# A change to a kernel

A Trainium2 kernel in raw Bass. Each change is traced through the code before it is run; then its result is given, and at the end why.

## The inputs

From the reference program:

~~~python
D_MODEL = 1024
BATCH = 1
SEQ = 256
DEPTH = 1
DEC_BATCH = 1
DEC_SEQ = 64
PAST_LEN = 512
CHUNK = 64
N_META = 16
Q_BLOCK = 128
M_HEADS = 4
M_DK = D_MODEL // M_HEADS
M_DV = D_MODEL // M_HEADS
M_QK = M_HEADS * M_DK
M_V = M_HEADS * M_DV
CONV_W = 4
A_HEADS = 8
NOPE_DIM = 128
ROPE_DIM = 64
V_HEAD = 128
Q_LORA = 3 * D_MODEL // 8
KV_LORA = D_MODEL // 4
ROPE_THETA = 10000.0
ATTN_SCALE = (NOPE_DIM + ROPE_DIM) ** -0.5
N_EXPERTS = 32
TOP_K = 4
D_FF = D_MODEL
SWIGLU_LIMIT = 7.0
SWIGLU_ALPHA = 1.702
MOE_BLOCK = 128
EPS = 1e-6
IN_SIZES = (2 * M_QK, M_V, M_V, M_HEADS, M_HEADS, Q_LORA, KV_LORA, ROPE_DIM, D_MODEL, D_MODEL)
IN_SPLITS = tuple(int(s) for s in np.cumsum(IN_SIZES)[:-1])
D_IN = int(sum(IN_SIZES))
kernel_name = 'hybrid_mlstm_mla_moe_stream_step'
~~~

The reference program's inputs, by name, type and shape:

~~~text
x_prompt: float32 [1, 256, 1024]
x_sample: float32 [1, 64, 1024]
cache_kv_latent: float32 [1, 1, 512, 256]
cache_k_rope: float32 [1, 1, 512, 64]
state_mlstm_C: float32 [1, 1, 4, 256, 256]
state_mlstm_n: float32 [1, 1, 4, 256]
state_mlstm_m: float32 [1, 1, 4]
state_conv: float32 [1, 1, 3, 2048]
meta_tokens: float32 [16, 1024]
g_mix_norm: float32 [1, 1024]
w_in: float32 [1, 1024, 6856]
b_if: float32 [1, 8]
w_conv: float32 [1, 4, 2048]
b_conv: float32 [1, 2048]
g_mh_norm: float32 [1, 1024]
w_proj_a: float32 [1, 1024, 1024]
g_q_norm: float32 [1, 384]
g_kv_norm: float32 [1, 256]
w_uq: float32 [1, 384, 1536]
w_uk: float32 [1, 256, 8, 128]
w_uv: float32 [1, 256, 8, 128]
w_proj_b: float32 [1, 1024, 1024]
w_out: float32 [1, 1024, 1024]
g_ffn_norm: float32 [1, 1024]
w_router: float32 [1, 1024, 32]
b_router: float32 [1, 32]
w_gate_up: float32 [1, 32, 1024, 2048]
b_gate_up: float32 [1, 32, 2048]
w_down: float32 [1, 32, 1024, 1024]
b_down: float32 [1, 32, 1024]
g_final_norm: float32 [1024]
~~~

## The kernel

This version passes the check below. Parts that the changes do not touch are left out, as marked.

~~~python
import concourse.bass as bass
import numpy as np
from concourse import mybir
from contextlib import ExitStack
F32 = mybir.dt.float32
I32 = mybir.dt.int32
U32 = mybir.dt.uint32
ALU = mybir.AluOpType
ACT = mybir.ActivationFunctionType
AX = mybir.AxisListType
D = 1024
KD = D // 128
TS, TM, TX = 64, 16, 256
TP = TM + TX
NT = TS + TP
PAST = 512
ROWS = [(0, 128), (128, 128), (256, NT - 256)]
CHUNKS = [(0, 64), (64, 16)] + [(80 + 64 * c, 64) for c in range(4)]
# ... lines 19 to 21 left out
NE, TOPK, BLK = 32, 4, 64
MAXB = NE + NT * TOPK // BLK
NB1 = MAXB + 2
SCALE = float(np.float32((NOPE + ROPE) ** -0.5))
EPS = 1e-6
LIMIT, ALPHA = 7.0, 1.702
NEG = -1e30
CONST_AT = {}
_at = 0
for _name, _n in [("ident", 128), ("ones", 128), ("below", 128), ("cos", NT), ("sin", NT), ("swap", 64),
                  ("mask", NT), ("sel", 4 * 128), ("expert", NE), ("block", NB1), ("lane", 1),
# ... lines 33 to 36 left out
def constants():
    c = np.zeros((128, CONST_N), np.float32)
    def put(name, a):
        o, n = CONST_AT[name]
        c[:a.shape[0], o:o + n] = a
    put("ident", np.eye(128))
    put("ones", np.ones((128, 128)))
    put("below", np.triu(np.ones((128, 128)), 1))
    half = ROPE // 2
    pos = np.concatenate([TM + PAST + np.arange(TS), np.arange(TP)]).astype(np.float32)
    freq = np.float32(10000.0) ** (-np.arange(half, dtype=np.float32) / np.float32(half))
    ang = (pos[None, :] * freq[:, None].astype(np.float32)).astype(np.float32)
    put("cos", np.concatenate([np.cos(ang), np.cos(ang)]))
    put("sin", np.concatenate([-np.sin(ang), np.sin(ang)]))
    put("swap", np.roll(np.eye(ROPE), half, axis=0))
# ... lines 52 to 58 stand in the diff
    put("sel", sel.reshape(4, 512))
    put("expert", np.tile(np.arange(NE), (128, 1)))
    put("block", np.tile(np.arange(NB1), (128, 1)))
    p = np.arange(128)[:, None]
    put("lane", p % 32)
    put("slot", np.tile(np.arange(BLK), (128, 1)))
    put("thr", np.tile(np.array([-1] + [BLK * n for n in range(1, 6)]), (128, 1)))
    first = np.repeat([c0 for c0, _ in ROWS], TOPK)[None, :]
    put("tok4", TOPK * (first + p - NT))
    put("pad", np.concatenate([TOPK * NT + p % BLK, 2 * (TOPK * NT + p % BLK) + p // BLK,
                               np.where(p % BLK, 2 * NT, NT - 1)], axis=1))
# ... lines 70 to 73 left out
SLOT = 4096
UPSLOT, DNSLOT = [4, 5, 3, 0], [1, 2]
def by_chunk(pair, h, src):
    return [(pair[:, TS * h:TS * h + TS], src[:, 0:TS]),
            (pair[:, 2 * TS + TM * h:2 * TS + TM * h + TM], src[:, TS:TS + TM]),
            (pair[:, 2 * (TS + TM):2 * NT].rearrange("p (c h t) -> p c h t", c=4, h=2)[:, :, h, :],
             src[:, TS + TM:NT].rearrange("p (c t) -> p c t", c=4))]
FILL_AT = {"q": 0, "ql": 1, 0: 2, 3: 3, 5: 4, 6: 5}
FILL_MLA = [("qk", n) for n in range(1, 16)] + [("v", n) for n in range(8)]
def mla_fill(hp, at):
    n = 6 * hp + FILL_AT[at] if at in FILL_AT else len(FILL_MLA)
    return FILL_MLA[n] if n < len(FILL_MLA) else None
def mlstm_fill(c, s):
    if c < 2:
# ... lines 88 to 93 stand in the diff
    j += [("cq", 0), ("igfr",), ("cq", 1), ("cq", 2)]
    j += [("ckv", 0), ("ckv", 1)] + [("cacheT", t) for t in range(4)] + [("ssq",), ("ssk",), ("krs",)]
    j += [("qk", 0)]
    for hp in range(4):
# ... lines 98 to 100 left out
        if hp == 0:
            j += [("kvrow", t) for t in range(4)] + [("cols",)]
        j += [mla_fill(hp, "q")] + [("qrs", hp, h) for h in (0, 1)] + [("ql", hp, i) for i in range(4)]
        j += [mla_fill(hp, "ql")]
        for n in range(8):
# ... lines 106 to 109 left out
            if n >= 2:
                j += [("ol", hp, n - 2)]
            if 1 <= n <= 6:
                j += [("pT", hp, n - 1, p) for p in range(2 if n == 1 else 1)]
# ... lines 114 to 126 stand in the diff
        if c:
            j += [("hT", c - 1)]
    j += [("hT", 5), ("g", 0), ("g", 1)]
    for n in range(8):
# ... lines 131 to 141 left out
def build(nc, i, o, x_rows_dram, y_rows_dram):
    with ExitStack() as ctx:
        def sb(name, shape, dt=F32):
            return ctx.enter_context(nc.sbuf_tensor(name, shape, dt))
        def sem(name):
            return ctx.enter_context(nc.semaphore(name))
        ring = sb("ring", [128, 6 * SLOT])
        r_xt = sb("r_xt", [128, KD * NT])
        r_o = sb("r_o", [128, KD * NT])
        r_kv = sb("r_kv", [128, 3968])
        r_qk = sb("r_qk", [128, 16 * (NT + 3)])
        r_v = sb("r_v", [128, KD * NT])
        r_c = sb("r_c", [128, 4112])
        const = sb("const", [128, CONST_N])
        bgu = sb("bgu", [128, 512])
        vec_rows = sb("vec_rows", [128, 128])
        conv_rows = sb("conv_rows", [48, 128])
        vec = sb("vec", [128, 112])
        convst = sb("convst", [128, 3, 16])
        b_router_b = sb("b_router_b", [128, NE])
        u_pad = sb("u_pad", [128, 2, NT + 6])
        sig = sb("sig", [128, 2, NT + 3])
        tail = sb("tail", [128, 2, 3, 16])
        tailrow = sb("tailrow", [96, 128])
        ss = sb("ss", [128, 16])
# ... lines 167 to 174 stand in the diff
        def cst(name, rows=128):
            at, n = CONST_AT[name]
            return const[0:rows, at:at + n]
        def r3(ap, a):
            return ap.rearrange("p (a b) -> p a b", a=a)
        ident = cst("ident")
        scratch = ring[:, 4 * SLOT:6 * SLOT]
        x_rows = r3(scratch[:, 0:3072], 3)
        xn_rows = r3(scratch[:, 3072:6144], 3)
        bd_rows = r_v[0:NE, 0:1024]
        xT = r3(r_xt[:, :], KD)
        qk = r3(r_qk[:, :], 16)
        vT = r3(r_v[:, :], KD)
        oT = r3(ring[:, 3 * SLOT:3 * SLOT + KD * NT], KD)
# ... lines 189 to 194 left out
        sq = r3(r_v[:, 0:5 * NT], 5)
        w_if = r3(r_qk[:, 4880:4880 + 512], KD)
        kr_raw = r_v[0:64, 5 * NT:6 * NT]
        kr_tmp = r_v[0:64, 6 * NT:7 * NT]
# ... lines 199 to 213 stand in the diff
        qx = r3(scratch[0:64, 2688:3360], 2)
        olat = scratch[:, 3360:4704].rearrange("p (r h t) -> p r h t", r=2, h=2)
        prob = r3(scratch[:, 4704:5856], 2)
        pT = scratch[:, 5856:7136].rearrange("p (b k q) -> p b k q", b=2, k=5)
        ukT = scratch[:, 7136:7648].rearrange("p (h r) -> p h r", h=2)
        qtmp = scratch[0:64, 7648:7984]
        cache_row = r3(r_c[:, 0:1280], 4)
        cache_lat = r3(r_c[:, 1280:2304], 2)
        cache_kr = r_c[0:64, 2304:2816]
        ovT = r3(r_o[:, :], KD)
        mixed = r3(r_kv[:, 0:KD * NT], KD)
        x1 = r3(r_c[:, 0:3072], 3)
# ... lines 226 to 231 left out
        def small(n, rows=128):
# ... lines 233 to 235 left out
            return r_qk[0:rows, a:a + n]
# ... lines 237 to 279 left out
        def up_w(k):
            at = UPSLOT[k // 2] * SLOT + 2 * D * (k % 2)
            return ring[:, at:at + 2 * D]
        def y_turn(t, r):
            n = 3 * r + t
            at = 4 * SLOT + D * n if n < 8 else 3 * SLOT + D * (n - 8)
            return ring[0:ROWS[t][1], at:at + D]
        def dn_w(j):
            at = DNSLOT[j // 2] * SLOT + 2 * D * (j % 2)
            return ring[:, at:at + 2 * D].rearrange("p (h f) -> p h f", h=2)
# ... lines 290 to 292 left out
        bank_full = [sem(f"bank_full{b}") for b in range(8)]
        bank_free = [sem(f"bank_free{b}") for b in range(8)]
        def bank(name):
            return banks[JOB[name] % 8]
        def filled(eng, *name):
            n = JOB[name]
            eng.wait_ge(bank_full[n % 8], n // 8 + 1)
        def taken(eng, *name):
            n = JOB[name]
            eng.wait_ge(bank_free[n % 8], n // 8 + 1)
        ld_const, ld_vec, ld_mem, ld_late, ld_ident, ld_bgu = map(sem, (
            "ld_const", "ld_vec", "ld_mem", "ld_late", "ld_ident", "ld_bgu"))
        ld_x = [sem(f"ld_rows{t}") for t in range(3)]
        ld_cache, ld_x1, ld_C, stored_kv = sem("ld_cache"), sem("ld_x1"), sem("ld_C"), sem("stored_kv")
        slot_in = [sem(f"slot_in{n}") for n in range(4)]
        up_in = [sem(f"up_in{n}") for n in range(8)]
        dn_in = [sem(f"dn_in{n}") for n in range(4)]
        (rms_v, rms_s, xn_ready, cq_ready, kv_ready, kr_ready, low_v, low_s, conv_done, sig_ready, qk_ready,
         tail_done, pad_set, ones_set, n_set, lg_d, lg_a, gates_x, gates4, wprev_ready, e_ready, q_scaled, hs_v, hs_s,
         hn_ready, q_ready, pmax, pnorm, mix_a, x1_ss, x1_v, x1_s, x2_ready, chosen_set, gate_x, gate_e, moe_tab,
         stored, stored_c) = map(sem, (
             "rms_v", "rms_s", "xn_ready", "cq_ready", "kv_ready", "kr_ready", "low_v", "low_s", "conv_done",
             "sig_ready", "qk_ready", "tail_done", "pad_set", "ones_set", "n_set", "lg_d", "lg_a", "gates_x", "gates4",
# ... lines 316 to 322 stand in the diff
             "m_dve", "m_pick", "m_turn", "m_hidT", "fin_v", "fin_ss", "fin_s", "fin_out", "all_out"))
        m_rows_in, m_read = sem("m_rows_in"), sem("m_read")
        x_sent, yrow_free = sem("x_sent"), sem("yrow_free")
        nblkT_set, cmpT_set, gates_norm, tab_d, idx_set, table_clear, be_set, idx_now = map(sem, (
            "nblkT_set", "cmpT_set", "gates_norm", "tab_d", "idx_set", "table_clear", "be_set",
            "idx_now"))
        bd_full, bd_free, pool_goes = sem("bd_full"), sem("bd_free"), sem("pool_goes")
        fin_y = [sem(f"fin_y{n}") for n in range(12)]
        fin_sum = sem("fin_sum")
        dve_step, act_step = sem("dve_step"), sem("act_step")
# ... lines 333 to 338 left out
        for n in range(4):
            in_at[f"qk{n}"] = (512 * n, 512)
# ... lines 341 to 346 left out
        for name, p in PANELS:
            if name in in_at:
                at, n = in_at[name]
                PV[name] = r3(pslot(p, 8 * n), 8)
                loads[name] = [(PV[name], w_in[:, :, at:at + n])]
# ... lines 352 to 373 left out
        def _(sp):
# ... lines 375 to 380 left out
            def panel(name):
                slot = dict(PANELS)[name]
                for dst, src in loads[name]:
                    sp.dma_start(dst, src).then_inc(slot_in[slot], 16)
# ... lines 385 to 498 left out
        def _(pe):
            def begin(*name):
                n = JOB[name]
                if n >= 8:
                    pe.wait_ge(bank_free[n % 8], n // 8)
                return banks[n % 8]
            def end(ins, *name):
                ins.then_inc(bank_full[JOB[name] % 8], 1)
            def group(out, pairs, **kw):
                for n, (l, r) in enumerate(pairs):
                    ins = pe.matmul(out, l, r, start=(n == 0), stop=(n == len(pairs) - 1), **kw)
                return ins
            def turn(out, src):
                return pe.transpose(out, src, ident[0:src.shape[0], 0:src.shape[0]])
# ... lines 513 to 534 left out
            pe.wait_ge(w_if_set, 3)
            b = begin("igfr")
            for k in range(KD):
                for row, w in ((0, w_if[:, k, :]), (64, PV["kv"][:, k, 256:320])):
                    ins = pe.matmul(b[row:row + 64, 0:NT], w, xT[:, k, :], start=(k == 0), stop=(k == KD - 1),
                                    skip_group_check=True)
# ... lines 541 to 568 left out
            def keys_turned():
# ... lines 570 to 578 left out
                for c, (c0, m) in enumerate(CHUNKS):
                    for q, row in enumerate((R_A, R_DN, R_WK)):
                        at = 12 * c + 4 * q
                        ins = turn(b[0:m, at:at + 4], row[:, c0:c0 + m])
                end(ins, "cols")
            def values_out(hp):
                for c in range(6):
                    taken(pe, "ol", hp, c)
                for h in (0, 1):
                    b = begin("ov", hp, h)
                    at = 128 * (2 * hp + h)
# ... lines 590 to 592 left out
            for hp in range(4):
                b = begin("ukT", hp)
                for h in (0, 1):
                    for r in (0, 1):
                        at = 128 * (2 * hp + h)
# ... lines 598 to 601 left out
                for h in (0, 1):
                    at = 192 * (2 * (hp % 2) + h)
# ... lines 604 to 642 left out
                def turn_probs(hp, c):
# ... lines 644 to 646 left out
                    for p in range(sizes[-1][0] + 1):
                        b = begin("pT", hp, c, p)
                        for pp, k, n, _ in sizes:
                            if pp == p:
                                ins = turn(b[0:n, 128 * (k % 4):128 * (k % 4) + 2 * m], pr[:, 128 * k:128 * k + n])
                        end(ins, "pT", hp, c, p)
                def attend(hp, c):
                    u, m, sizes = 6 * hp + c, CHUNKS[c][1], key_tiles(c)
                    pt = pT[:, u % 2, :, :]
                    for p in range(sizes[-1][0] + 1):
                        taken(pe, "pT", hp, c, p)
                    b = begin("ol", hp, c)
                    for r in (0, 1):
                        ins = group(b[:, 128 * r:128 * r + 2 * m],
                                    [(row[0:n, 128 * r:128 * r + 128], pt[0:n, k, 0:2 * m]) for _, k, n, row in sizes])
                    end(ins, "ol", hp, c)
# ... lines 663 to 669 left out
                    if 1 <= c <= 6:
                        turn_probs(hp, c - 1)
                    fill(mla_fill(hp, c))
            values_out(3)
# ... lines 674 to 682 stand in the diff
            for n in range(8):
                taken(pe, "v", n)
            pe.wait_ge(qk_ready, 16)
            for hp in range(4):
                for h in (0, 1):
                    taken(pe, "ov", hp, h)
            def heads_turned(c):
# ... lines 690 to 698 stand in the diff
                for s in range(2):
                    b = begin("krow", c, s)
                    for k in range(4):
                        ins = turn(b[0:m, 128 * k:128 * k + 128], qk[:, 8 + 4 * s + k, q0:q0 + m])
                    end(ins, "krow", c, s)
                for s in range(2):
                    b = begin("vrow", c, s)
                    for k in range(4):
# ... lines 707 to 715 stand in the diff
                taken(pe, "s", c)
                for s in range(2):
                    taken(pe, "krow", c, s)
                    taken(pe, "vrow", c, s)
                if c == 0:
                    pe.wait_ge(ones_set, 1)
                    pe.wait_ge(ld_C, 16)
                    pe.wait_ge(n_set, 1)
# ... lines 724 to 741 stand in the diff
                    for n in range(8):
                        taken(pe, "upd", c, n)
                    b = begin("nT", c)
                    end(turn(b[0:8, 0:128], C[:, :, 256]), "nT", c)
# ... lines 746 to 750 left out
            for c in range(6):
                taken(pe, "hT", c)
# ... lines 753 to 757 left out
            def out_half(t, s):
                c0, m = ROWS[t]
                panel_here(pe, f"wo{s}")
                b = begin("out", t, s)
                end(group(b[0:m, :], [(mixed[:, k, c0:c0 + m], PV[f"wo{s}"][:, k, :]) for k in range(8)]), "out", t, s)
            def x2_turned(t):
                m = ROWS[t][1]
                pe.wait_ge(x2_ready, t + 1)
                for s in range(2):
                    b = begin("x2T", t, s)
                    for k in range(4):
                        ins = turn(b[:, m * k:m * k + m], x2[0:m, t, 128 * (4 * s + k):128 * (4 * s + k) + 128])
                    end(ins, "x2T", t, s)
# ... lines 771 to 785 left out
            def count(t):
                n = ROWS[t][1]
                pe.wait_ge(chosen_set, t + 1)
                pe.matmul(pos[:, NE * t:NE * t + NE], cst("below")[0:n, :], chosen[0:n, t, :], start=(t == 0), stop=True,
                          skip_group_check=True)
                ins = pe.matmul(pos[:, NE * (t + 1):4 * NE].rearrange("p (a e) -> p a e", e=NE), cst("ones")[0:n, :],
                                chosen[0:n, t:t + 1, :].broadcast_to([n, 3 - t, NE]), start=(t == 0), stop=(t == 2),
                                skip_group_check=True)
# ... lines 794 to 812 left out
            pairs = [(inslot[0:m, 4 * t + k, :], spread[0:m, 4 * t + k, :]) for t, (_, m) in enumerate(ROWS)
                     for k in range(4)]
            b = begin("tab")
            for n, (l, r) in enumerate(pairs):
                for half_ in range(2):
                    ins = pe.matmul(b[BLK * half_:BLK * half_ + BLK, 0:NB1], l, r, start=(n == 0), stop=(n == len(pairs) - 1),
                                    skip_group_check=True)
# ... lines 820 to 846 left out
            def bias(b):
# ... lines 848 to 923 left out
        def _(act):
            steps = [0]
            def step(ins):
                steps[0] += 1
                ins.then_inc(act_step, 1)
                act.wait_ge(act_step, steps[0])
            def take(ins, *name):
                n = JOB[name]
                ins.then_inc(bank_free[n % 8], 1)
                act.wait_ge(bank_free[n % 8], n // 8 + 1)
            def signal(ins, s, v):
                ins.then_inc(s, 1)
                act.wait_ge(s, v)
            def copy(out, src, scale=1.0):
                return act.activation(out, src, ACT.Copy, scale=scale)
            at = 0
            for name, n in (("g_mix_norm", 8), ("b_conv", 16), ("w_conv", 64), ("g_mh_norm", 8), ("g_q_norm", 3),
# ... lines 941 to 943 left out
                act.dma_start(vec_rows[at:at + n, :], flat.rearrange("(a b) -> a b", b=128)).then_inc(ld_vec, 16)
# ... lines 945 to 1023 left out
            for hp in range(4):
# ... lines 1025 to 1039 left out
                for c in range(7):
                    if c < 6:
# ... lines 1042 to 1045 left out
                        parts = [(0, PAST), (PAST, TS)] if c == 0 else [(0, CHUNKS[c][0] + m - TS)]
                        for p, (at, n) in enumerate(parts):
                            take(act.activation(prob[0:2 * m, u % 2, at:at + n], bank(("sc", hp, c, p))[0:2 * m, 0:n],
                                                ACT.Exp, bias=st[0:2 * m, u % 2, 3:4], scale=SCALE,
                                                accum_out=st[0:2 * m, u % 2, 4 + p:5 + p]), "sc", hp, c, p)
                    if c == 1 and hp:
                        values_out(hp - 1)
                    if c:
                        u, (c0, m) = 6 * hp + c - 1, CHUNKS[c - 1]
# ... lines 1055 to 1059 left out
                        if c == 1:
                            take(copy(pT[:, u % 2, 0:4, :], p), "pT", hp, 0, 0)
                            filled(act, "pT", hp, 0, 1)
                            take(copy(pT[0:64, u % 2, 4, :], bank(("pT", hp, 0, 1))[0:64, 0:128]), "pT", hp, 0, 1)
                        else:
                            f, rest = n // 128, n % 128
                            if f:
                                step(copy(pT[:, u % 2, 0:f, 0:2 * m], p[:, 0:f, 0:2 * m]))
                            take(copy(pT[0:rest, u % 2, f, 0:2 * m], p[0:rest, f, 0:2 * m]), "pT", hp, c - 1, 0)
                    fill(mla_fill(hp, c))
            values_out(3)
            for h in range(4):
                filled(act, "wi", h)
                take(copy(wib[:, h, :], bank(("wi", h))[:, 0:NT]), "wi", h)
                step(copy(wprev[:, h, 0:1], wib[:, h, 63:64]))
# ... lines 1075 to 1112 stand in the diff
                if c in (0, 5):
                    filled(act, "nT", c)
                    take(copy(nrow[:, c // 5, :], bank(("nT", c))[0:8, 0:128]), "nT", c)
            for n in range(8):
                fill(("g", n))
            def norm_x1(t):
                n = ROWS[t][1]
                taken(act, "out", t, 0)
                taken(act, "out", t, 1)
                signal(act.activation(x2[0:n, t, :], x1[0:n, t, :], ACT.Square, accum_out=ss[0:n, 8 + t:9 + t]),
                       x1_ss, t + 1)
                act.wait_ge(x1_v, t + 1)
                signal(act.activation(ss[0:n, 8 + t:9 + t], ss[0:n, 8 + t:9 + t], ACT.Sqrt), x1_s, t + 1)
            def x2_turned(t):
                c0, m = ROWS[t]
                for s in range(2):
                    filled(act, "x2T", t, s)
                    take(copy(x2T[:, 4 * s:4 * s + 4, c0:c0 + m],
# ... lines 1131 to 1134 left out
            for t, (_, n) in enumerate(ROWS):
                act.wait_ge(gate_x, t + 1)
                signal(act.activation(gate[0:n, t, 0:4], gate[0:n, t, 0:4], ACT.Exp, accum_out=gsum[0:n, t:t + 1]),
                       gate_e, t + 1)
            filled(act, "gT")
            take(copy(gateT, bank(("gT",))[0:NE, 0:NT]), "gT")
# ... lines 1141 to 1146 left out
            with act.Fori(0, nb) as b:
# ... lines 1148 to 1152 left out
                copy(hidT[:, :, :], banks[1][:, :].rearrange("p (j s) -> p j s", j=4)).then_inc(m_hidT, 1)
                act.wait_ge(m_down, 4 * b + 4)
                copy(yrow, banks[4][:, :]).then_inc(m_yrow, 1)
# ... lines 1156 to 1175 left out
        def _(dve):
            steps = [0]
            def step(ins):
                steps[0] += 1
                ins.then_inc(dve_step, 1)
                dve.wait_ge(dve_step, steps[0])
            def take(ins, *name):
                n = JOB[name]
                ins.then_inc(bank_free[n % 8], 1)
                dve.wait_ge(bank_free[n % 8], n // 8 + 1)
            def signal(ins, s, v):
                ins.then_inc(s, 1)
                dve.wait_ge(s, v)
            def ts(out, a, s1, op0, s2=None, op1=ALU.bypass):
                return dve.tensor_scalar(out, a, s1, s2, op0, op1)
            def tt(out, a, b, op):
                return dve.tensor_tensor(out, a, b, op)
            def stt(out, a, s, b, op0, op1):
                return dve.scalar_tensor_tensor(out=out, in0=a, scalar=s, in1=b, op0=op0, op1=op1)
# ... lines 1195 to 1222 left out
            step(tt(R_LF, R_B, R_MX, ALU.subtract))
            for c0, m in CHUNKS:
                s = slice(c0, c0 + m)
                step(dve.tensor_tensor_scan(R_B[:, s], cst("ones", 4)[:, 0:m], R_LF[:, s], 0.0, ALU.mult, ALU.add))
            step(tt(R_A, R_IG, R_B, ALU.subtract))
            for c, (c0, m) in enumerate(CHUNKS):
                s, e = slice(c0, c0 + m), slice(c0 + m - 1, c0 + m)
                step(dve.tensor_tensor_scan(R_MX[:, s], R_A[:, s], R_A[:, s], mst[:, c:c + 1], ALU.max, ALU.max))
                new = 8 if c == 0 else c + 1
                step(tt(mst[:, new:new + 1], R_B[:, e], R_MX[:, e], ALU.add))
                step(ts(R_WI[:, s], R_MX[:, s], mst[:, c:c + 1], ALU.subtract))
                step(ts(R_WK[:, s], R_A[:, s], R_MX[:, e], ALU.subtract))
            signal(tt(R_DN, R_B, R_MX, ALU.add), gates_x, 1)
            for n, (name, r, w) in enumerate((("ssq", rq, QL), ("ssk", rk, KVL))):
                filled(dve, name)
                ins = ts(r, bank((name,))[:, 0:NT], 1.0 / w, ALU.mult, EPS, ALU.add)
                take(ins, name)
                signal(ts(ss[:, 15:16], r[:, 0:1], 1.0, ALU.mult), low_v, n + 1)
            filled(dve, "krs")
            take(tt(kr_tmp, bank(("krs",))[0:64, 0:NT], cst("sin", 64), ALU.mult), "krs")
            step(tt(krT, kr_raw, cst("cos", 64), ALU.mult))
            signal(tt(krT, krT, kr_tmp, ALU.add), kr_ready, 1)
            dve.wait_ge(low_s, 1)
            step(dve.reciprocal(rk, rk))
            for n in range(2):
                signal(stt(lat[:, n, :], lat[:, n, :], vec[:, V_GKV + n:V_GKV + n + 1], rk, ALU.mult, ALU.mult),
                       kv_ready, n + 1)
            dve.wait_ge(low_s, 2)
            step(dve.reciprocal(rq, rq))
# ... lines 1252 to 1261 stand in the diff
                def w(j):
                    return vec[:, V_WCONV + 16 * j + n:V_WCONV + 16 * j + n + 1]
                step(ts(qk[:, n, :], u[:, 0:339], w(0), ALU.mult, vec[:, V_BCONV + n:V_BCONV + n + 1], ALU.add))
                for j in (1, 2):
                    step(stt(qk[:, n, :], u[:, j:j + 339], w(j), qk[:, n, :], ALU.mult, ALU.add))
                signal(stt(qk[:, n, :], u[:, 3:342], w(3), qk[:, n, :], ALU.mult, ALU.add), conv_done, n + 1)
                dve.wait_ge(sig_ready, n + 1)
                signal(stt(qk[:, n, :], qk[:, n, :], 1.0 if n < 8 else 1.0 / 16, sig[:, n % 2, :],
                           ALU.mult, ALU.mult), qk_ready, n + 1)
            def fill(name):
# ... lines 1272 to 1274 left out
                if kind == "qk":
# ... lines 1276 to 1278 left out
                elif kind == "o":
                    taken(dve, "o", n)
                    step(ts(oT[:, n, :], oT[:, n, :], vec[:, V_GMH + n:V_GMH + n + 1], ALU.mult))
                elif kind == "yb":
                    taken(dve, "g", 8 + n)
# ... lines 1284 to 1287 left out
                elif kind == "ya":
                    taken(dve, "g", n)
# ... lines 1290 to 1292 left out
            for hp in range(4):
# ... lines 1294 to 1312 left out
                for c in range(8):
                    if c < 6:
                        u, m = 6 * hp + c, CHUNKS[c][1]
                        s = st[0:2 * m, u % 2, :]
                        parts = [PAST, TS] if c == 0 else [CHUNKS[c][0] + m - TS]
# ... lines 1318 to 1322 left out
                        signal(ts(s[:, 3:4], s[:, 0:1], -SCALE, ALU.mult), pmax, u + 1)
                    if 1 <= c <= 6:
                        u, (c0, m) = 6 * hp + c - 1, CHUNKS[c - 1]
                        n = PAST + TS if c == 1 else c0 + m - TS
                        s = st[0:2 * m, u % 2, :]
                        for p in range(2 if c == 1 else 1):
                            taken(dve, "sc", hp, c - 1, p)
                        if c == 1:
                            step(tt(s[:, 4:5], s[:, 4:5], s[:, 5:6], ALU.add))
                        step(dve.reciprocal(s[:, 6:7], s[:, 4:5]))
                        signal(ts(prob[0:2 * m, u % 2, 0:n], prob[0:2 * m, u % 2, 0:n], s[:, 6:7], ALU.mult),
                               pnorm, u + 1)
                    if c >= 2:
                        c0, m = CHUNKS[c - 2]
                        filled(dve, "ol", hp, c - 2)
                        p = bank(("ol", hp, c - 2))[:, 0:256].rearrange("p (r q) -> p r q", r=2)[:, :, 0:2 * m]
                        for r in (0, 1):
                            ins = dve.tensor_copy(olat[:, r, :, c0:c0 + m],
                                                  p[:, r, :].rearrange("p (h t) -> p h t", h=2))
                            if r:
                                take(ins, "ol", hp, c - 2)
                            else:
# ... lines 1345 to 1369 stand in the diff
                    if h < 3:
                        step(ins)
                    else:
                        signal(ins, q_scaled, c + 1)
# ... lines 1374 to 1393 stand in the diff
                        take(dve.tensor_copy(C[:, n, :], p), "upd", c, n)
                    else:
# ... lines 1396 to 1409 stand in the diff
                    heads_out(c - 1)
            heads_out(5)
            for n in range(8):
                fill(("ya", n))
# ... lines 1414 to 1423 left out
            def norm_x1(t):
# ... lines 1425 to 1427 left out
                signal(ts(r, r, 1.0 / D, ALU.mult, EPS, ALU.add), x1_v, t + 1)
                dve.wait_ge(x1_s, t + 1)
                step(dve.reciprocal(r, r))
                signal(stt(x2[0:m, t, :], x1[0:m, t, :], r, g_ffn_b[0:m, :], ALU.mult, ALU.mult), x2_ready, t + 1)
# ... lines 1432 to 1465 left out
            step(dve.tensor_tensor_scan(pend, cst("ones")[:, 0:NE], nblk, 0.0, ALU.mult, ALU.add))
# ... lines 1467 to 1520 left out
            with dve.Fori(0, nb) as b:
                dve.wait_ge(m_gate, b + 1)
                ts(gt, banks[2][:, :], LIMIT, ALU.min).then_inc(m_gt, 1)
                ts(pick, lane, be[:, bass.ds(dve.snap(b + 1), 1)], ALU.is_equal).then_inc(m_pick, 1)
                dve.wait_ge(m_up, 8 * b + 8)
                ts(up, banks[3][:, :], LIMIT, ALU.min, -LIMIT, ALU.max).then_inc(m_read, 1)
# ... lines 1527 to 1531 left out
                stt(hid, up, 1.0, gt, ALU.add, ALU.mult).then_inc(m_hid, 1)
# ... lines 1533 to 1568 left out
        def _(pool):
            pool.memset(u_pad[:, :, 67:70], 0.0).then_inc(pad_set, 1)
            pool.memset(w_if, 0.0).then_inc(w_if_set, 1)
            panel_here(pool, "ifq")
            pool.wait_ge(w_if_set, 1)
            pool.tensor_copy(w_if[:, :, 0:4], PV["ifq"][:, :, 0:4]).then_inc(w_if_set, 1)
            pool.tensor_copy(w_if[:, :, 32:36], PV["ifq"][:, :, 4:8]).then_inc(w_if_set, 1)
            def store(dst, src, s=stored):
                pool.dma_start(dst, src).then_inc(s, 16)
            for t, (c0, m) in enumerate(KEYS):
                taken(pool, "kvrow", t)
# ... lines 1580 to 1583 left out
                    store(o["s_lat"][0, 0], kvrow[0:m, t, 0:256], stored_kv)
                    store(o["s_kr"][0, 0], kvrow[0:m, t, 256:320], stored_kv)
            for n in range(16):
                taken(pool, "qk", n)
# ... lines 1588 to 1595 stand in the diff
            pool.wait_ge(gates_x, 1)
            for w, name in enumerate(("s_m", "p_m")):
                pool.dma_start(o[name][0].rearrange("b h -> h b"), mst[:, 8 - 2 * w:9 - 2 * w],
                               allow_slow_non_contiguous=True).then_inc(stored, 16)
            for c, w in ((0, "s"), (5, "p")):
                for n in range(8):
                    taken(pool, "upd", c, n)
                store(o[w + "_C"][0, 0].rearrange("h (b p) e -> p (h b) e", p=128), C[:, :, 0:256], stored_c)
                taken(pool, "nT", c)
# ... lines 1605 to 1671 left out
~~~

## The check

Each version is built for the chip and then run in the instruction-level simulator with its race detector on. The run must end, and the outputs must be finite and agree with the reference within bounds. A version can fail by a data race, a semaphore race, a deadlock, NaN or inf, wrong values, a read of memory that it has not written, or a refusal by the build. The simulator fills memory that was never written with NaN and refuses most reads of bytes that still belong to an earlier tile.

## Change 1, to the kernel above

~~~diff
--- before.py
+++ after.py
@@ -52,7 +52,7 @@
     mask = np.zeros((64, NT))
     for c0, n in CHUNKS:
         mask[:, c0:c0 + n] = np.where(np.arange(64)[:, None] <= np.arange(n)[None, :], 0.0, NEG)
-    put("mask", mask)
+    put("mask", np.concatenate([mask, mask]))
     sel = np.zeros((4, 4, 128))
     for h in range(4):
         sel[h, h] = 1
@@ -88,6 +88,11 @@
         return ("o", 4 * c + s)
     n = 2 * (c - 2) + s // 2
     return ("yb", n) if s % 2 else ("g", 8 + n)
+UPD = [0, 4, 1, 5, 2, 6, 3, 7]
+def at_heads(g, m):
+    return slice(64 * g, 64 * g + m)
+def both_heads(m):
+    return [slice(0, 128)] if m == 64 else [at_heads(0, m), at_heads(1, m)]
 def job_list():
     j = [("vecT",), ("convT",)]
     j += [("xT", t, s) for t in range(3) for s in range(2)]
@@ -114,13 +119,13 @@
             if mla_fill(hp, n):
                 j += [mla_fill(hp, n)]
     j += [("ov", 3, h) for h in (0, 1)]
-    j += [("wi", h) for h in range(4)] + [("mx", h) for h in range(4)] + [("convrow",)]
+    j += [("wi", h) for h in range(4)] + [("mx", p) for p in range(2)] + [("convrow",)]
     for c in range(6):
         j += [("krow", c, s) for s in range(2)] + [("vrow", c, s) for s in range(2)] + [("s", c)]
         j += [mlstm_fill(c, 0)]
-        j += [("num", c, h) for h in range(4)]
+        j += [("num", c, p) for p in range(2)]
         j += [mlstm_fill(c, 1)]
-        j += [("upd", c, i) for i in range(8)]
+        j += [("upd", c, i) for i in UPD]
         j += [mlstm_fill(c, 2), mlstm_fill(c, 3)]
         if c in (0, 5):
             j += [("nT", c)]
@@ -167,8 +172,8 @@
         b_if = sb("b_if", [36, 1])
         mst = sb("mst", [4, 16])
         wprev = sb("wprev", [128, 4, 6])
-        colT = sb("colT", [64, 6, 3, 4])
-        hs = sb("hs", [64, 8, 4])
+        colT = sb("colT", [128, 6, 3, 4])
+        hs = sb("hs", [128, 8, 2])
         nrow = sb("nrow", [8, 2, 128])
         st = sb("st", [128, 2, 8])
         wrow = sb("wrow", [4, 2, NT])
@@ -199,15 +204,15 @@
         rows4 = r3(r_o[0:4, :], 8)
         R_IG, R_LF, R_B, R_A, R_DN, R_WK = (rows4[:, n, :] for n in range(6))
         R_MX, R_WI = wrow[:, 0, :], wrow[:, 1, :]
-        krow = r3(scratch[0:64, 0:2048], 2)
-        vrow = r3(scratch[0:64, 2048:4104], 2)
-        emat = r3(scratch[0:64, 4104:5448], 4)
+        krow = r3(scratch[:, 0:1024], 2)
+        vrow = r3(scratch[:, 2048:3076], 2)
+        emat = r3(scratch[:, 4104:4776], 2)
         wib = r3(scratch[:, 5448:6792], 4)
-        sT = r3(scratch[0:64, 6792:7048], 4)
-        junk = scratch[0:64, 7048:7304]
-        wexp = r3(scratch[0:64, 7304:7560], 4)
+        sT = r3(scratch[:, 6792:6920], 2)
+        junk = scratch[:, 7048:7304]
+        wexp = r3(scratch[:, 7304:7432], 2)
         C = r3(r_c[:, 0:2056], 8)
-        num = r_c[0:64, 2056:4112].rearrange("p (b h e) -> p b h e", b=2, h=4)
+        num = r_c[:, 2056:3084].rearrange("p (b h e) -> p b h e", b=2, h=2)
         qn = r3(scratch[:, 0:672], 2)
         qlat = r3(scratch[:, 672:2016], 2)
         qr = scratch[0:64, 2016:2688]
@@ -316,7 +321,7 @@
              "wprev_ready", "e_ready", "q_scaled", "hs_v", "hs_s", "hn_ready", "q_ready", "pmax", "pnorm", "mix_a",
              "x1_ss", "x1_v", "x1_s", "x2_ready", "chosen_set", "gate_x", "gate_e", "moe_tab", "stored", "stored_c"))
         m_glu, gates_set, kr_in = sem("m_glu"), sem("gates_set"), sem("kr_in")
-        w_if_set = sem("w_if_set")
+        w_if_set, num_clear = sem("w_if_set"), sem("num_clear")
         (m_xrow, m_gath, m_xg, m_gt, m_sig, m_hid, m_yrow, m_gate, m_up, m_down, m_store, m_dve, m_pick, m_turn, m_hidT,
          fin_v, fin_ss, fin_s, fin_out, all_out) = map(sem, (
              "m_xrow", "m_gath", "m_xg", "m_gt", "m_sig", "m_hid", "m_yrow", "m_gate", "m_up", "m_down", "m_store",
@@ -674,9 +679,13 @@
             for h in range(4):
                 b = begin("wi", h)
                 end(group(b[:, 0:NT], [(cst("sel", 4)[:, 128 * h:128 * h + 128], R_WI)]), "wi", h)
-            for h in range(4):
-                b = begin("mx", h)
-                end(group(b[0:64, 0:NT], [(cst("sel", 4)[:, 128 * h:128 * h + 64], R_MX)]), "mx", h)
+            for p in range(2):
+                b = begin("mx", p)
+                for g in range(2):
+                    h = p + 2 * g
+                    ins = pe.matmul(b[64 * g:64 * g + 64, 0:NT], cst("sel", 4)[:, 128 * h:128 * h + 64], R_MX, start=True,
+                                    stop=True, skip_group_check=True)
+                end(ins, "mx", p)
             pe.wait_ge(tail_done, 16)
             b = begin("convrow")
             end(turn(b[0:96, 0:128], tail[:, :, :, :].rearrange("p a b c -> p (a b c)")), "convrow")
@@ -690,9 +699,9 @@
                 m = CHUNKS[c][1]
                 pe.wait_ge(hn_ready, c + 1)
                 b = begin("hT", c)
-                for k in range(8):
-                    ins = turn(b[:, 64 * k:64 * k + m],
-                               num[0:m, c % 2, k // 2, 128 * (k % 2):128 * (k % 2) + 128])
+                for k in range(4):
+                    src = num[:, c % 2, k // 2, 128 * (k % 2):128 * (k % 2) + 128]
+                    ins = turn(b[:, 128 * k:128 * k + 128], src)
                 end(ins, "hT", c)
             for c, (c0, m) in enumerate(CHUNKS):
                 q0 = qcol(c0)
@@ -707,9 +716,13 @@
                         ins = turn(b[0:m, 128 * k:128 * k + 128], vT[:, 4 * s + k, c0:c0 + m])
                     end(ins, "vrow", c, s)
                 b = begin("s", c)
-                for h in range(4):
-                    ins = group(b[0:m, 64 * h:64 * h + m],
-                                [(qk[:, 8 + 2 * h + j, q0:q0 + m], qk[:, 2 * h + j, q0:q0 + m]) for j in range(2)])
+                for p in range(2):
+                    for j in range(2):
+                        for g in range(2):
+                            h = p + 2 * g
+                            ins = pe.matmul(b[at_heads(g, m), 64 * p:64 * p + m], qk[:, 8 + 2 * h + j, q0:q0 + m],
+                                            qk[:, 2 * h + j, q0:q0 + m], start=(j == 0), stop=(j == 1),
+                                            skip_group_check=True)
                 end(ins, "s", c)
                 fill(mlstm_fill(c, 0))
                 pe.wait_ge(q_scaled, c + 1)
@@ -724,18 +737,24 @@
                 else:
                     for n in range(8):
                         taken(pe, "upd", c - 1, n)
-                for h in range(4):
-                    b = begin("num", c, h)
-                    v = vrow[0:m, c % 2, 257 * h:257 * h + 257]
-                    pairs = [(sT[0:m, h, 0:m], v)]
-                    if c != 1:
-                        pairs += [(qk[:, 2 * h + j, q0:q0 + m], C[:, 2 * h + j, :]) for j in range(2)]
-                    end(group(b[0:m, 0:257], pairs), "num", c, h)
+                for p in range(2):
+                    b = begin("num", c, p)
+                    for g in range(2):
+                        rows = at_heads(g, m)
+                        ins = pe.matmul(b[rows, 0:257], sT[rows, p, 0:m], vrow[rows, c % 2, 257 * p:257 * p + 257],
+                                        start=True, stop=(c == 1), skip_group_check=True)
+                    for j in range(2 if c != 1 else 0):
+                        for g in range(2):
+                            k = 2 * (p + 2 * g) + j
+                            ins = pe.matmul(b[at_heads(g, m), 0:257], qk[:, k, q0:q0 + m], C[:, k, :], start=False,
+                                            stop=(j == 1), skip_group_check=True)
+                    end(ins, "num", c, p)
                 fill(mlstm_fill(c, 1))
-                for n in range(8):
+                for n in UPD:
                     b = begin("upd", c, n)
-                    end(group(b[:, 0:257], [(krow[0:m, c % 2, 128 * n:128 * n + 128],
-                                             vrow[0:m, c % 2, 257 * (n // 2):257 * (n // 2) + 257])]), "upd", c, n)
+                    rows, k = at_heads(n // 4, m), n % 4
+                    end(group(b[:, 0:257], [(krow[rows, c % 2, 128 * k:128 * k + 128],
+                                             vrow[rows, c % 2, 257 * (k // 2):257 * (k // 2) + 257])]), "upd", c, n)
                 fill(mlstm_fill(c, 2))
                 fill(mlstm_fill(c, 3))
                 if c in (0, 5):
@@ -1075,38 +1094,54 @@
                 signal(copy(wprev[:, h, 1:6], wib[:, h, 79:NT:64]), wprev_ready, h + 1)
             filled(act, "convrow")
             take(copy(tailrow[:, :], bank(("convrow",))[0:96, 0:128]), "convrow")
-            for h in range(4):
-                taken(act, "mx", h)
+            for p in range(2):
+                taken(act, "mx", p)
             taken(act, "cols")
             for c, (c0, m) in enumerate(CHUNKS):
                 if c:
                     taken(act, "s", c - 1)
-                for h in range(4):
-                    signal(act.activation(wexp[0:m, h, 0:m], emat[0:m, h, c0:c0 + m], ACT.Exp,
-                                          bias=colT[0:m, c, 0, h:h + 1]), e_ready, 4 * c + h + 1)
+                for p in range(2):
+                    for rows in both_heads(m):
+                        ins = act.activation(wexp[rows, p, 0:m], emat[rows, p, c0:c0 + m], ACT.Exp,
+                                             bias=colT[rows, c, 0, p:p + 1])
+                        if rows.stop > 64:
+                            signal(ins, e_ready, 2 * c + p + 1)
+                        else:
+                            step(ins)
                 if c >= 2:
                     filled(act, "upd", c - 2, 7)
                 for s in range(2):
                     filled(act, "krow", c, s)
                     p = bank(("krow", c, s))
-                    h = 2 * s
-                    step(copy(krow[0:m, c % 2, 256 * h:256 * h + 256], p[0:m, 0:256], colT[0:m, c, 2, h:h + 1]))
-                    take(copy(krow[0:m, c % 2, 256 * h + 256:256 * h + 512], p[0:m, 256:512],
-                              colT[0:m, c, 2, h + 1:h + 2]), "krow", c, s)
+                    h, rows = 2 * s, at_heads(s, m)
+                    step(copy(krow[rows, c % 2, 0:256], p[0:m, 0:256], colT[0:m, c, 2, h:h + 1]))
+                    take(copy(krow[rows, c % 2, 256:512], p[0:m, 256:512], colT[0:m, c, 2, h + 1:h + 2]), "krow", c, s)
                 for s in range(2):
                     filled(act, "vrow", c, s)
-                    v = vrow[0:m, c % 2, :].rearrange("p (h e) -> p h e", h=4)[:, 2 * s:2 * s + 2, 0:256]
+                    v = vrow[at_heads(s, m), c % 2, :].rearrange("p (h e) -> p h e", h=2)[:, :, 0:256]
                     take(copy(v, bank(("vrow", c, s))[0:m, :].rearrange("p (h e) -> p h e", h=2)), "vrow", c, s)
                 fill(mlstm_fill(c, 0))
+                if c == 1:
+                    act.wait_ge(num_clear, 1)
                 if c >= 2:
                     filled(act, "hT", c - 2)
-                for h in range(4):
-                    filled(act, "num", c, h)
-                    p = bank(("num", c, h))
-                    step(act.activation(junk[0:m, 0:256], p[0:m, 0:256], ACT.Square, accum_out=hs[0:m, 0, h:h + 1]))
-                    take(copy(num[0:m, c % 2, h, :], p[0:m, 0:257]), "num", c, h)
-                act.wait_ge(hs_v, c + 1)
-                signal(act.activation(hs[0:m, 4, :], hs[0:m, 3, :], ACT.Sqrt), hs_s, c + 1)
+                for p in range(2):
+                    filled(act, "num", c, p)
+                    b = bank(("num", c, p))
+                    for rows in both_heads(m):
+                        step(act.activation(junk[rows, 0:256], b[rows, 0:256], ACT.Square, accum_out=hs[rows, 0, p:p + 1]))
+                        ins = copy(num[rows, c % 2, p, :], b[rows, 0:257])
+                        if rows.stop > 64:
+                            take(ins, "num", c, p)
+                        else:
+                            step(ins)
+                for rows in both_heads(m):
+                    act.wait_ge(hs_v, c + 1)
+                    ins = act.activation(hs[rows, 4, :], hs[rows, 3, :], ACT.Sqrt)
+                    if rows.stop > 64:
+                        signal(ins, hs_s, c + 1)
+                    else:
+                        step(ins)
                 fill(mlstm_fill(c, 1))
                 fill(mlstm_fill(c, 2))
                 fill(mlstm_fill(c, 3))
@@ -1252,10 +1287,15 @@
             def cols_out():
                 filled(dve, "cols")
                 p = bank(("cols",))
-                step(dve.tensor_copy(colT[:, 0, :, :], p[0:64, 0:12].rearrange("p (a b) -> p a b", a=3)))
-                step(dve.tensor_copy(colT[0:16, 1, :, :], p[0:16, 12:24].rearrange("p (a b) -> p a b", a=3)))
-                take(dve.tensor_copy(colT[:, 2:6, :, :], p[0:64, 24:72].rearrange("p (c a b) -> p c a b", c=4, a=3)),
-                     "cols")
+                def cols(c, g):
+                    m, at, heads = CHUNKS[c][1], 12 * c, slice(0, 4) if g == 0 else slice(2, 4)
+                    dst = colT[at_heads(g, m), c, :, 0:heads.stop - heads.start]
+                    return dve.tensor_copy(dst, p[0:m, at:at + 12].rearrange("p (a b) -> p a b", a=3)[:, :, heads])
+                for c in range(6):
+                    step(cols(c, 0))
+                    if c < 5:
+                        step(cols(c, 1))
+                take(cols(5, 1), "cols")
             def conv_silu(n):
                 taken(dve, "qk", n)
                 u = u_pad[:, n % 2, :]
@@ -1345,25 +1385,35 @@
                                 step(ins)
                     fill(mla_fill(hp, c))
             signal(dve.tensor_copy(C[:, :, 256], vec[:, V_N0:V_N0 + 8]), n_set, 1)
-            for h in range(4):
-                filled(dve, "mx", h)
-                take(stt(emat[:, h, :], bank(("mx", h))[0:64, 0:NT], -1.0, cst("mask", 64), ALU.mult, ALU.add),
-                     "mx", h)
+            for p in range(2):
+                filled(dve, "mx", p)
+                take(stt(emat[:, p, :], bank(("mx", p))[:, 0:NT], -1.0, cst("mask"), ALU.mult, ALU.add),
+                     "mx", p)
             def heads_out(c):
                 c0, m = CHUNKS[c]
                 filled(dve, "hT", c)
-                take(tt(oT[:, :, c0:c0 + m],
-                        bank(("hT", c))[:, :].rearrange("p (k t) -> p k t", k=8)[:, :, 0:m],
-                        oT[:, :, c0:c0 + m], ALU.mult), "hT", c)
+                p = bank(("hT", c))[:, :].rearrange("p (k g t) -> p k g t", k=4, g=2)
+                for g in range(2):
+                    o_ = oT[:, 4 * g:4 * g + 4, c0:c0 + m]
+                    ins = tt(o_, p[:, :, g, 0:m], o_, ALU.mult)
+                    if g == 0:
+                        step(ins)
+                    else:
+                        take(ins, "hT", c)
             dve.wait_ge(wprev_ready, 4)
             for c, (c0, m) in enumerate(CHUNKS):
                 q0 = qcol(c0)
                 if c:
-                    filled(dve, "num", c - 1, 3)
-                dve.wait_ge(e_ready, 4 * c + 4)
+                    filled(dve, "num", c - 1, 1)
+                dve.wait_ge(e_ready, 2 * c + 2)
                 filled(dve, "s", c)
-                take(tt(sT[0:m, :, 0:m], bank(("s", c))[0:m, 0:256].rearrange("p (h l) -> p h l", h=4)[:, :, 0:m],
-                        wexp[0:m, :, 0:m], ALU.mult), "s", c)
+                for rows in both_heads(m):
+                    ins = tt(sT[rows, :, 0:m], bank(("s", c))[rows, 0:128].rearrange("p (h l) -> p h l", h=2)[:, :, 0:m],
+                             wexp[rows, :, 0:m], ALU.mult)
+                    if rows.stop > 64:
+                        take(ins, "s", c)
+                    else:
+                        step(ins)
                 for h in range(4):
                     q = qk[:, 2 * h:2 * h + 2, q0:q0 + m]
                     ins = tt(q, q, wib[:, h:h + 1, c0:c0 + m].broadcast_to([128, 2, m]), ALU.mult)
@@ -1374,20 +1424,25 @@
                 if c == 2:
                     dve.wait_ge(stored_kv, 16 * 8)
                 fill(mlstm_fill(c, 0))
-                for h in range(4):
-                    taken(dve, "num", c, h)
-                qn_ = num[0:m, c % 2, :, 256]
-                step(stt(hs[0:m, 1, :], qn_, -1.0, qn_, ALU.mult, ALU.max))
-                step(tt(hs[0:m, 1, :], hs[0:m, 1, :], colT[0:m, c, 1, :], ALU.max))
-                step(dve.reciprocal(hs[0:m, 2, :], hs[0:m, 1, :]))
-                step(tt(hs[0:m, 3, :], hs[0:m, 2, :], hs[0:m, 2, :], ALU.mult))
-                step(tt(hs[0:m, 3, :], hs[0:m, 3, :], hs[0:m, 0, :], ALU.mult))
-                signal(ts(hs[0:m, 3, :], hs[0:m, 3, :], 1.0 / 256, ALU.mult, EPS, ALU.add), hs_v, c + 1)
+                for p in range(2):
+                    taken(dve, "num", c, p)
+                for rows in both_heads(m):
+                    qn_ = num[rows, c % 2, :, 256]
+                    step(stt(hs[rows, 1, :], qn_, -1.0, qn_, ALU.mult, ALU.max))
+                    step(tt(hs[rows, 1, :], hs[rows, 1, :], colT[rows, c, 1, 0:2], ALU.max))
+                    step(dve.reciprocal(hs[rows, 2, :], hs[rows, 1, :]))
+                    step(tt(hs[rows, 3, :], hs[rows, 2, :], hs[rows, 2, :], ALU.mult))
+                    step(tt(hs[rows, 3, :], hs[rows, 3, :], hs[rows, 0, :], ALU.mult))
+                    ins = ts(hs[rows, 3, :], hs[rows, 3, :], 1.0 / 256, ALU.mult, EPS, ALU.add)
+                    if rows.stop > 64:
+                        signal(ins, hs_v, c + 1)
+                    else:
+                        step(ins)
                 fill(mlstm_fill(c, 1))
                 if c == 1:
                     dve.wait_ge(stored_c, 16)
                     filled(dve, "nT", 0)
-                for n in range(8):
+                for n in UPD:
                     filled(dve, "upd", c, n)
                     p = bank(("upd", c, n))[:, 0:257]
                     if c == 1:
@@ -1396,14 +1451,15 @@
                         take(stt(C[:, n, :], C[:, n, :], wprev[:, n // 2, c:c + 1], p, ALU.mult, ALU.add),
                              "upd", c, n)
                 dve.wait_ge(hs_s, c + 1)
-                step(dve.reciprocal(hs[0:m, 5, :], hs[0:m, 4, :]))
-                step(tt(hs[0:m, 5, :], hs[0:m, 5, :], hs[0:m, 2, :], ALU.mult))
-                for h in range(4):
-                    ins = ts(num[0:m, c % 2, h, 0:256], num[0:m, c % 2, h, 0:256], hs[0:m, 5, h:h + 1], ALU.mult)
-                    if h < 3:
-                        step(ins)
-                    else:
-                        signal(ins, hn_ready, c + 1)
+                for rows in both_heads(m):
+                    step(dve.reciprocal(hs[rows, 5, :], hs[rows, 4, :]))
+                    step(tt(hs[rows, 5, :], hs[rows, 5, :], hs[rows, 2, :], ALU.mult))
+                    for p in range(2):
+                        ins = ts(num[rows, c % 2, p, 0:256], num[rows, c % 2, p, 0:256], hs[rows, 5, p:p + 1], ALU.mult)
+                        if p == 1 and rows.stop > 64:
+                            signal(ins, hn_ready, c + 1)
+                        else:
+                            step(ins)
                 fill(mlstm_fill(c, 2))
                 fill(mlstm_fill(c, 3))
                 if c:
@@ -1588,8 +1644,9 @@
                 pool.tensor_copy(tail[:, 0, :, n], u_pad[:, n % 2, 64:67])
                 pool.tensor_copy(tail[:, 1, :, n], u_pad[:, n % 2, 339:342]).then_inc(tail_done, 1)
             filled(pool, "ov", 3, 1)
-            ones = vrow.rearrange("p c (h e) -> p c h e", h=4)[:, :, :, 256]
+            ones = vrow.rearrange("p c (h e) -> p c h e", h=2)[:, :, :, 256]
             pool.memset(ones, 1.0).then_inc(ones_set, 1)
+            pool.memset(num[:, 1, :, :], 0.0).then_inc(num_clear, 1)
             taken(pool, "convrow")
             for w, name in enumerate(("s_conv", "p_conv")):
                 store(o[name][0, 0].rearrange("j (c p) -> (j c) p", p=128), tailrow[48 * w:48 * w + 48, :])
~~~

### Trace

1. The hunks, in order.
- `mask` is stacked to 128 rows.
- `UPD`, `at_heads` and `both_heads` are new. Head h sits at slot p = h % 2, partitions 64g onward, g = h // 2.
- `job_list`: `mx` and `num` fall from 4 jobs to 2, and `upd` follows `UPD`. Bank numbers shift.
- `colT` becomes [128,6,3,4] and `hs` [128,8,2].
- `krow`, `vrow`, `emat`, `sT`, `junk`, `wexp` and `num` become 128 partitions high with half the columns.
- `num_clear` is a new semaphore.
- PE: `mx`, `hT`, `s`, `num` and `upd` are rewritten.
- ACT: `wexp`, krow/vrow copies, Square, copy and Sqrt are rewritten.
- DVE: `cols_out`, `emat`, `heads_out`, `sT`, `hs` and the scaling of `num` are rewritten.
- Pool: the ones view changes, and a memset of `num[:, 1]` is added.

2. Shapes. krow: 1024 / 2 = 512. vrow: 1028 / 2 = 514 = 2·257. emat: 672 / 2 = 336 = NT. sT and wexp: 128 / 2 = 64. num: 1028 = 2·2·257. All divide, and each column range lies inside its old range. `colT` and `hs` do not grow per partition. `put("mask", ...)` writes 128 rows, and `cst("mask")` reads 128.

3. Does partition 64..127 of these ranges still belong to attention? Old users there are `qn`, `qlat`, `olat`, `prob`, `pT`, `ukT` and `cache_lat`, all finally read by PE no later than in `ov 3 1`. DVE writes emat after `filled(dve, "mx", p)`, and mx follows ov on PE. ACT has passed `filled(act, "wi", h)`, also after ov. Matmuls start and complete in program order, by the Trainium skill's tensor engine page. Pool waits `filled(pool, "ov", 3, 1)` before both memsets. The memset covers r_c columns 2570 to 3083; `cache_kr` (2304:2816) was last read by PE before that. `x1` overlaps num as before; its load's wait is left out. Nothing in the printed lines shows a broken lifetime.

4. `cols_out`. c = 0, g = 0 writes colT[0:64, 0, :, 0:4]; g = 1 writes colT[64:128, 0, :, 0:2] from heads 2:4. c = 1 writes 0:16 and 64:80. Loop c = 5 writes g = 0, and the final `take(cols(5, 1), "cols")` writes g = 1. Is an unwritten cell read? krow scaling reads `colT[0:m, c, 2, h:h + 1]` with h to 3 on low rows, all written. The wexp bias and the `hs` max read columns 0:2 on both halves, written as well. Source partition 0 and destination 64 differ, but each operand takes its own start partition; no two SBUF inputs of one DVE operation differ here.

5. `mx`. For p = 0, h = 0 goes to rows 0:64 and h = 2 to 64:128, both with start=True. The zero region is bank × written quadrants, so the second start clears quadrants 2 and 3 only. DVE then reads all 128 rows, both halves written.

6. `s`. Order for p = 0: (j0,g0), (j0,g1), (j1,g0), (j1,g1). The g1 start does not touch g0's quadrants, so j1 accumulates. The p = 1 start at columns 64:128 clears the p = 0 bits, but those groups are over and their data stays. At m = 16 the rows are 0:16 and 64:80, quadrants 0 and 2. DVE reads only `[:, :, 0:m]` on those rows. Correct.

7. `num`. First matmul: `sT[rows, p, 0:m]` and `vrow[rows, ...]` start at the same partition, 64g. Output rows are 64g as well. K = 64, M = 64, and start clears only that half. Then K = 128 matmuls with start=False add to set bits. At c = 1 there are none, and stop=(c == 1) agrees. vrow slot p on half g holds head 2g + p, since the s-th vrow bank carries heads 2s, 2s+1.

8. Could the g = 0 and g = 1 matmuls of step 7 collide? They use row tiles 0 and 64 and write one bank. The PSUM page quotes the vendor that different row tiles must not access one bank at once, while its measured collision is for one bank × quadrant, and it states that accesses by different engines to different quadrants of one bank run clean. Here the quadrants are 0-1 against 2-3 (or 0 against 2). Whether the detector applies the vendor's stricter wording is not settled by the code. This stays a risk.

9. `upd`. n = 0,4,1,5,2,6,3,7 alternates row halves, and eight consecutive jobs take eight different banks, so M = 128 outputs from two row tiles never share a bank untaken. n = 6: rows 64 onward, k = 2, krow columns 256:384, vrow columns 257:514, head 3 = 6 // 2. The last job is still n = 7, so `filled(act, "upd", c - 2, 7)` covers the whole set. DVE consumes in `UPD` order.

10. `hT`. Each turn takes 128 rows, output columns 128k + 64g + t, filling 512 columns exactly. Chunk 1 writes only rows 0:16 and 64:80 of buffer 1; are the others NaN? Pool's `memset(num[:, 1, :, :], 0.0)` covers them, and `act.wait_ge(num_clear, 1)` at c = 1 precedes ACT's writes. PE reaches them through `hn_ready`, set by DVE after taking num from ACT. Buffer 0 is first written by chunk 0 with m = 64, so it is full. `heads_out`: k = 2p + half, and oT index 2h + half = 4g + k, matching `oT[:, 4 * g:4 * g + 4]`.

11. ACT/DVE handshakes. e_ready rises on the upper rows only, to 2c + 1 and 2c + 2; DVE waits 2c + 2. At m = 64 one slice has stop 128; at m = 16 the stops are 16 and 80, so one signal each. `hs_v`, `hs_s` and `hn_ready` rise once per chunk. The repeated `act.wait_ge(hs_v, c + 1)` is met already. ACT overwrites hs[:, 0] for c + 1 after its own `hs_s` for c, which waited on `hs_v`, after DVE's read. sT rewriting waits `filled(dve, "num", c - 1, 1)`, the last num job. wexp rewriting waits `taken(act, "s", c - 1)`.

12. Could the shifted banks deadlock? Within a chunk the jobs are krow 0,1, vrow 2,3, s 4, fill 5, num 6,7, fill 8, upd 9..16, fills 17,18. The last upd needs the bank of fill 8, which ACT reaches after `hs_s` and DVE after `hs_v`, neither needing an upd of this chunk. Fill 17 needs upd 9, taken by DVE in order. No cycle. hT of c - 1 is issued at the end of chunk c and is awaited by ACT only in chunk c + 1.

13. Left-out lines may name `num` or `mx` jobs; none printed names a job that no longer exists.

14. No certain fault was found. The riskiest new read is the full-height turn of chunk 1's `num`, closed by the memset with `num_clear`. The remaining doubt is the two row tiles in one num bank, in disjoint quadrants. The forecast is a pass.

Verdict before the run: it passes the check (chance of passing: 77 in 100).

### Result

The version passed the check. It also gave the right result on a Trainium2 chip.

## Why change 1 passed

A near version failed with a data race:

~~~text
PsumBankConflict: PSUM bank conflict (core 0): PE WRITE(bank0) and the earlier PE WRITE(bank0) both use PSUM bank 0, partitions 0-31, and nothing orders them: the earlier instruction is PE instruction #913 and engine PE is only synchronized with PE instructions through #891. PSUM collision: two Tensor Engine matmuls from different row tiles (stationary operands at SBUF partitions 0 and 64, tiling mode 32x128) write the same PSUM bank quadrant (partitions 0-127 and 0-127) without ordering. The PE array runs different row tiles of one tiling mode concurrently; on trn2 this is NRT error 1004 (PSUM_COLLISION) at 4 or more fp32 columns per matmul and silently wrong sums at 1-2 columns.
[cut]
~~~

From that version to this one:

~~~diff
--- before.py
+++ after.py
@@ -322,5 +322,5 @@
              "x1_ss", "x1_v", "x1_s", "x2_ready", "chosen_set", "gate_x", "gate_e", "moe_tab", "stored", "stored_c"))
         m_glu, gates_set, kr_in = sem("m_glu"), sem("gates_set"), sem("kr_in")
-        w_if_set = sem("w_if_set")
+        w_if_set, num_clear = sem("w_if_set"), sem("num_clear")
         (m_xrow, m_gath, m_xg, m_gt, m_sig, m_hid, m_yrow, m_gate, m_up, m_down, m_store, m_dve, m_pick, m_turn, m_hidT,
          fin_v, fin_ss, fin_s, fin_out, all_out) = map(sem, (
@@ -702,11 +702,5 @@
                 for k in range(4):
                     src = num[:, c % 2, k // 2, 128 * (k % 2):128 * (k % 2) + 128]
-                    if m == 64:
-                        ins = turn(b[:, 128 * k:128 * k + 128], src)
-                    else:
-                        for g in range(2):
-                            rows = at_heads(g, m)
-                            ins = pe.transpose(b[:, 128 * k + 64 * g:128 * k + 64 * g + m], src[rows, :],
-                                               ident[rows, rows])
+                    ins = turn(b[:, 128 * k:128 * k + 128], src)
                 end(ins, "hT", c)
             for c, (c0, m) in enumerate(CHUNKS):
@@ -1128,4 +1122,6 @@
                     take(copy(v, bank(("vrow", c, s))[0:m, :].rearrange("p (h e) -> p h e", h=2)), "vrow", c, s)
                 fill(mlstm_fill(c, 0))
+                if c == 1:
+                    act.wait_ge(num_clear, 1)
                 if c >= 2:
                     filled(act, "hT", c - 2)
@@ -1651,4 +1647,5 @@
             ones = vrow.rearrange("p c (h e) -> p c h e", h=2)[:, :, :, 256]
             pool.memset(ones, 1.0).then_inc(ones_set, 1)
+            pool.memset(num[:, 1, :, :], 0.0).then_inc(num_clear, 1)
             taken(pool, "convrow")
             for w, name in enumerate(("s_conv", "p_conv")):
~~~

The easiest place to break is turning chunk 1 (m = 16), whose two head groups sit in `num` rows 0:16 and 64:80.

The near version turned them separately with `pe.transpose(b[:, 128 * k + 64 * g:128 * k + 64 * g + m], src[rows, :],`. The stationary operands start at partitions 0 and 64, while each output covers all 128 partitions of one bank. The message names exactly that: row tiles 0 and 64, tiling mode 32x128, partitions 0-127 both, no ordering. The pair is likely chunk 1's `hT`, since m = 64 took the single turn.

The passing version makes one full-height `ins = turn(b[:, 128 * k:128 * k + 128], src)` per k, so one row tile serves the bank. That reads rows 16:64 and 80:128, which chunk 1 never writes; `pool.memset(num[:, 1, :, :], 0.0).then_inc(num_clear, 1)` fills them, and `act.wait_ge(num_clear, 1)` orders ACT's copies after it.

The deciding rule, in the message and the Trainium skill's PSUM page, is that different row tiles of one tiling mode must not write one bank × quadrant unordered. The two `sT` matmuls of each passing `num` job also use row tiles 0 and 64 in one bank, but through `b[rows, 0:257]` their outputs keep to disjoint quadrants.

The trace in hindsight. The forecast was right. Step 10 looked at the right place: it found the unwritten rows of chunk 1 and the memset and `num_clear` that close them. It did not say that splitting the turn would collide, the danger the near version met; steps 8 and 9 raised row tiles only for `num` and `upd`.

Step 1 is wrong on one buffer: `junk` becomes 128 partitions high but keeps its 256 columns (`scratch[:, 7048:7304]`), so it is not halved; nothing later rests on this. 

Step 8's doubt is settled for this kernel: the two row tiles in disjoint quadrants of one `num` bank passed the detector, and the chip gave the right result. The vendor sentence on the PSUM page is wider, saying bank. Step 3's lifetimes, including the wait for the `x1` load, rested partly on left-out lines.

To carry over. When heads are packed at partitions 0 and 64 of a tile, check each PE write by row tile and by output quadrants: disjoint quadrants passed here, while split transposes covering the same quadrants collided. If a full-height transpose replaces them, find the write that fills the unused rows and the wait that orders it.
